# A change to a kernel

A Trainium2 kernel in raw Bass. Each change is traced through the code before it is run; then its result is given, and at the end why.

## The inputs

From the reference program:

~~~python
D_MODEL = 1024
BATCH = 1
SEQ = 512
DEPTH = 2
GRID_W = 64
CTX_LEN = 256
N_MIXERS = 2
N_MLA_LAYERS = (DEPTH + 1) // 2
N_CONV_LAYERS = DEPTH // 2
MLA_HEADS = 8
QK_NOPE = 128
QK_ROPE = 64
QK_DIM = QK_NOPE + QK_ROPE
V_DIM = 128
Q_LORA = 384
KV_LORA = 256
ROPE_FREQS = QK_ROPE // 4
ROPE_THETA = 10000.0
ATTN_SCALE = QK_DIM ** -0.5
Q_BLOCK = 128
CONV_WIDTH = 3
N_EXPERTS = 16
EC_CAPACITY = 2
D_EXPERT = 1024
EPS = 1e-6
ADA_INIT = 0.5
kernel_name = "hybrid_mla_shortconv_ecmoe_dit"
_drawn_inputs = setup_inputs
def setup_inputs(seed: int = 0) -> dict:
    key = jax.random.key(seed)
    ks = jax.random.split(key, 24)
    def nrm(k, shape, scale):
        return jax.random.normal(k, shape, jnp.float32) * scale
    return {
        "x": nrm(ks[0], (BATCH, SEQ, D_MODEL), 1.0),
        "c": nrm(ks[1], (BATCH, D_MODEL), 1.0),
        "ctx": nrm(ks[2], (BATCH, CTX_LEN, D_MODEL), 1.0),
        "c_ctx": nrm(ks[3], (D_MODEL,), 1.0),
        "norm_mix": 1.0 + nrm(ks[4], (DEPTH, D_MODEL), 0.1),
        "norm_ffn": 1.0 + nrm(ks[5], (DEPTH, D_MODEL), 0.1),
        "ada_w": nrm(ks[6], (DEPTH, D_MODEL, 6 * D_MODEL), ADA_INIT * D_MODEL ** -0.5),
        "ada_b": nrm(ks[7], (DEPTH, 6 * D_MODEL), 0.01),
        "mla_w_in": nrm(ks[8], (N_MLA_LAYERS, D_MODEL, Q_LORA + KV_LORA + QK_ROPE), D_MODEL ** -0.5),
        "mla_q_norm": 1.0 + nrm(ks[9], (N_MLA_LAYERS, Q_LORA), 0.1),
        "mla_w_qb": nrm(ks[10], (N_MLA_LAYERS, Q_LORA, MLA_HEADS * QK_DIM), Q_LORA ** -0.5),
        "mla_kv_norm": 1.0 + nrm(ks[11], (N_MLA_LAYERS, KV_LORA), 0.1),
        "mla_w_kvb": nrm(ks[12], (N_MLA_LAYERS, KV_LORA, MLA_HEADS * (QK_NOPE + V_DIM)), KV_LORA ** -0.5),
        "mla_q_gain": 1.0 + nrm(ks[13], (N_MLA_LAYERS, QK_DIM), 0.1),
        "mla_k_gain": 1.0 + nrm(ks[14], (N_MLA_LAYERS, QK_DIM), 0.1),
        "mla_w_out": nrm(ks[15], (N_MLA_LAYERS, MLA_HEADS * V_DIM, D_MODEL), (MLA_HEADS * V_DIM) ** -0.5),
        "conv_w_in": nrm(ks[16], (N_CONV_LAYERS, D_MODEL, 3 * D_MODEL), D_MODEL ** -0.5),
        "conv_w": nrm(ks[17], (N_CONV_LAYERS, CONV_WIDTH, D_MODEL), CONV_WIDTH ** -0.5),
        "conv_w_out": nrm(ks[18], (N_CONV_LAYERS, D_MODEL, D_MODEL), D_MODEL ** -0.5),
        "router_w": nrm(ks[19], (DEPTH, D_MODEL, N_EXPERTS), D_MODEL ** -0.5),
        "exp_w_gate": nrm(ks[20], (DEPTH, N_EXPERTS, D_MODEL, D_EXPERT), D_MODEL ** -0.5),
        "exp_w_up": nrm(ks[21], (DEPTH, N_EXPERTS, D_MODEL, D_EXPERT), D_MODEL ** -0.5),
        "exp_w_down": nrm(ks[22], (DEPTH, N_EXPERTS, D_EXPERT, D_MODEL), D_EXPERT ** -0.5),
    }
def setup_inputs(seed=0):
    import zlib
    import numpy as np
    out = dict(_drawn_inputs(seed))
    spreads = {}
    factors = {'ctx': 4.267,
     'ada_b': 3.113,
     'mla_q_norm': 8.0,
     'mla_kv_norm': 5.673,
     'mla_q_gain': 8.0,
     'mla_k_gain': 8.0,
     'norm_ffn': 4.217}
    for name, (base, spread) in spreads.items():
        noise = np.random.default_rng([zlib.crc32(name.encode()), seed]).standard_normal(out[name].shape)
        drawn = base * np.exp(spread * noise) if base else spread * noise
        out[name] = __import__('jax').numpy.asarray(drawn.astype(out[name].dtype))
    for name, factor in factors.items():
        out[name] = (out[name] * factor).astype(out[name].dtype)
    return out
~~~

## The kernel

This version passes the check below. Parts that the changes do not touch are left out, as marked.

~~~python
from contextlib import ExitStack
import numpy as np
import concourse.bass as bass
from concourse import mybir
F32 = mybir.dt.float32
U32 = mybir.dt.uint32
ALU = mybir.AluOpType
ACT = mybir.ActivationFunctionType
AX = mybir.AxisListType
P = 128
BANK = 512
GRID_W = 64
ROPE_THETA = 10000.0
EPS = 1e-6
EC_CAPACITY = 2
class Chain:
    def __init__(self, eng, sem):
        self.eng, self.sem, self.n = eng, sem, 0
    def link(self, ins):
        self.n = self.n + 1
        ins.then_inc(self.sem, 1)
        self.eng.wait_ge(self.sem, self.n)
# ... lines 23 to 25 left out
def build(nc, x, c, ctx, c_ctx, norm_mix, norm_ffn, ada_w, ada_b, mla_w_in, mla_q_norm, mla_w_qb,
          mla_kv_norm, mla_w_kvb, mla_q_gain, mla_k_gain, mla_w_out, conv_w_in, conv_w, conv_w_out,
          router_w, exp_w_gate, exp_w_up, exp_w_down, ident_in, rope_in, tok_in, out):
    _, T, D = x.shape
# ... lines 30 to 44 left out
    E, FF = exp_w_gate.shape[1], exp_w_gate.shape[3]
    CAP = EC_CAPACITY * T // E
    SCALE = float(QK) ** -0.5
    HALF = D // 2
    SCR = KEYS // 2
    GROUP = 4 * BANK
# ... lines 51 to 56 left out
    with es:
        def sb(name, cols, dt=F32, rows=P):
# ... lines 59 to 64 left out
        PS = es.enter_context(nc.psum_tensor("ps", [P, 8, BANK], F32))
# ... lines 66 to 73 left out
        ident = sb("ident", P)
# ... lines 75 to 212 left out
        hid, y_s, pick, tok_ids, xs, xsT = (view(small, n * BANK, BANK) for n in range(6))
# ... lines 214 to 280 left out
        def quarter(rows, q):
            lo = (q // 4) * HALF + q % 4
            return rows[:, lo:lo + HALF - 3:4]
# ... lines 284 to 292 left out
        def _(sp):
            sp.dma_start(cond_rows[0:KC, :], c.rearrange("a (k p) -> (a k) p", p=P)).then_inc(cond_in, 16)
            sp.dma_start(cond_rows[KC:2 * KC, :], c_ctx.rearrange("(k p) -> k p", p=P)).then_inc(cond_in, 16)
            sp.dma_start(ident, ident_in).then_inc(cond_in, 16)
# ... lines 297 to 305 left out
            for lo, src in vecs:
                sp.dma_start(vec_rows[lo:lo + src.shape[0], :], src).then_inc(vec_in, 16)
# ... lines 308 to 329 left out
            def load_mix_bias(L):
                sp.dma_start(gate_mix, ada_b[L:L + 1, 2 * D:3 * D].to_broadcast([P, D])).then_inc(misc_in, 16)
# ... lines 332 to 352 left out
            for h in range(2):
                sp.dma_start(rope_gain[:, h, :], (mla_q_gain, mla_k_gain)[h][:, NOPE:QK].to_broadcast([P, ROPE])).then_inc(misc_in, 16)
# ... lines 355 to 413 left out
            def load_aside(L, m, h):
# ... lines 415 to 420 left out
                else:
                    sp.dma_start(aside[m][h], rows[:, m, h * BANK:(h + 1) * BANK]).then_inc(aside_in, 16)
# ... lines 423 to 500 left out
        def _(pe):
            mm, tr = nc.tensor.matmul, nc.tensor.transpose
# ... lines 503 to 537 left out
            def ada_collect(c):
                first = GROUPS[c][0][1]
                sums = ada_part[c % 2]
                for q in range(4):
                    cols = sums[:, q * P:(q + 1) * P] if first == 0 else quarter(sums, q)
                    last = tr(PS[:, MOD_BANK[c], q * P:(q + 1) * P], cols, ident)
                if first == 2:
                    for h in range(2):
                        last = mm(PS[:, GATE_BANKS[c][h], :], ident[:, 32 * h:32 * h + 1].to_broadcast([P, P]), sums,
# ... lines 547 to 550 left out
            tr(PS[:, 7, 0:2 * KC], cond_rows[0:2 * KC, :], ident[0:2 * KC, 0:2 * KC]).then_inc(setup_T, 1)
            def x_T(t):
                pe.wait_ge(xn_in, t + 1)
                for h in range(2):
                    if t == XT - 1:
                        pe.wait_ge((inT_a, inT_d)[h], 1)
                    for q in range(4):
                        last = tr(PS[:, (2 * t + h) % 6, q * P:(q + 1) * P], rows_in[:, CT + t, (4 * h + q) * P:(4 * h + q + 1) * P], ident)
                    last.then_inc(inT, 1)
            def context_T(g):
# ... lines 561 to 565 left out
                for q in range(4):
                    m, t = 2 * g + q // 2, q % 2
                    last = tr(PS[:, 6 + g % 2, q * P:(q + 1) * P], rows_in[:, t, m * P:(m + 1) * P], ident)
                last.then_inc(inT, 1)
            def low_rank(m, parts):
# ... lines 571 to 573 left out
                for c in parts:
                    last = mm(PS[:, c, :], w_in[:, m, c * P:(c + 1) * P], hT[:, m, CX:KEYS], start=m == 0, stop=m == KC - 1)
                    if m == KC - 1:
                        last.then_inc(lat_done, 1)
            def low_rank_kr(m, bank, lo, half):
                for h in range(2):
                    last = mm(PS[64 * h:64 * h + 64, bank, 0:half], w_in[:, m, QL + KVL:LAT], hT[:, m, lo + h * half:lo + (h + 1) * half],
# ... lines 581 to 583 left out
            def kr_T(n, bank):
                for b in range((2, 1)[n]):
                    last = tr(PS[:, bank, b * P:(b + 1) * P], kr_cols[n][:, b * P:(b + 1) * P], ident)
# ... lines 587 to 592 left out
            tr(PS[:, 7, P:P + NR], vec_rows[0:NR, :], ident[0:NR, 0:NR])
            for m in range(4):
                last = tr(PS[:, 7, 2 * P + 16 * m:2 * P + 16 * m + NFR], quarter(ffn_rows[0:NFR, :], m), ident[0:NFR, 0:NFR])
# ... lines 596 to 622 left out
            for c in range(KVC):
                for m in range(KC):
                    last = mm(PS[:, 6, c * CX:(c + 1) * CX], w_in[:, m, QL + c * P:QL + (c + 1) * P], hT[:, m, 0:CX],
# ... lines 626 to 630 left out
            for t in range(XT):
                mm(PS[:, 1, t:t + 1], lat_sq[0][:, t * P:(t + 1) * P], ones, start=True, stop=True)
                last = mm(PS[:, 1, XT + t:XT + t + 1], lat_sq[QC][:, t * P:(t + 1) * P], ones, start=True, stop=True)
# ... lines 634 to 637 left out
            for t in range(CT):
                last = mm(PS[:, 0, t:t + 1], lat_sq[QC + KVC][:, t * P:(t + 1) * P], ones, start=True, stop=True)
# ... lines 640 to 657 left out
            def project(n, s, units):
# ... lines 659 to 670 left out
                if s >= XT:
                    for q in range(KVC):
                        last = mm(PS[:, b, :], kvlT[:, q, (s - XT) * P:(s - XT + 1) * P],
                                  w_kvb[:, q, n * BANK:(n + 1) * BANK], start=q == 0, stop=q == KVC - 1)
                else:
                    for q in range(QC):
                        last = mm(PS[:, b, 0:2 * QK], qlT[:, q, s * P:(s + 1) * P],
                                  w_qb[:, q, n * 2 * QK:(n + 1) * 2 * QK], start=q == 0, stop=q == QC - 1)
                last.then_inc(proj, 1)
            def turn(n, groups):
# ... lines 681 to 687 left out
                for g in groups:
# ... lines 689 to 712 left out
                    for q, src in enumerate(srcs[g]):
                        last = tr(PS[:, 4 + g % 2, q * P:(q + 1) * P], src, ident)
                    last.then_inc(trn, 1)
            def pair(i):
# ... lines 717 to 719 left out
                def scores(t):
# ... lines 721 to 724 left out
                    for j in range(2):
                        wait(pe, exp_done, 8 * i + 2 * t - 1 + j)
                        for h in range(2):
                            mm(PS[:, 2 * j + h, 0:SCR], qT[:, j, t * P:(t + 1) * P], kT[:, j, h * SCR:(h + 1) * SCR],
                               start=True, stop=False)
                    for h in range(2):
                        for j in range(2):
                            last = mm(PS[:, 2 * j + h, 0:SCR], qTr[64 * j:64 * j + 64, t * P:(t + 1) * P],
                                      kTr[64 * j:64 * j + 64, h * SCR:(h + 1) * SCR], start=False, stop=True)
                    last.then_inc(s_done, 1)
                def probs_T(t):
                    for n, (b, parts) in enumerate(PT_PARTS):
# ... lines 737 to 752 left out
                        for c, (j, q) in enumerate(parts):
                            last = tr(PS[:, b, c * P:(c + 1) * P], prob[:, j, q * P:(q + 1) * P], ident)
                        last.then_inc(pT_done, 1)
                def values(m):
# ... lines 757 to 764 left out
                    for j in range(2):
                        for q in range(NT):
                            last = mm(PS[:, 6, j * 2 * P:(j + 1) * 2 * P], kv[:, q, 256 * j + NOPE:256 * j + NOPE + VD],
# ... lines 768 to 838 left out
            def mixer_out(L):
# ... lines 840 to 846 left out
                def product(t, h, ks):
# ... lines 848 to 854 left out
                    for k in ks:
                        last = mm(PS[:, 2 * (t % 2) + h, :], mixT[L][:, k, t * P:(t + 1) * P], w_out[L][h][:, k, :],
# ... lines 857 to 859 left out
                def rows(t, h):
# ... lines 861 to 866 left out
                    for q in range(4):
                        last = tr(PS[:, 4 + h, q * P:(q + 1) * P], quarter(acc[:, t, :], 4 * h + q), ident)
                    last.then_inc(xT_ps, 1)
                def logits(t, h):
# ... lines 871 to 875 left out
                    for q in range(4):
                        k = 4 * h + q
                        last = mm(parts_at(t)[32 * q:32 * q + 32, :], router_w2[L][:, k * E:(k + 2) * E], xT[:, k * P:(k + 1) * P],
# ... lines 879 to 881 left out
                def fold_logits(t):
# ... lines 883 to 885 left out
                    mm(PS[:, 6, 2 * P:2 * P + E], lg_part, fold, start=True, stop=True).then_inc(lg_done, 1)
                def constant():
                    for q in range(4):
                        for h in range(2):
                            k = 4 * h + q
                            last = mm(PS[32 * q:32 * q + 32, 6, 3 * P:3 * P + 1], router_w2[L][:, k * E:(k + 2) * E],
                                      modv[L][1][:, 0, k, 0:1], start=h == 0, stop=h == 1)
                    last.then_inc(cst_ps, 1)
                def fold_constant():
                    pe.wait_ge(cst_ok, 3 * L + 1)
                    mm(PS[:, 6, 2 * P + E:2 * P + 2 * E], cst.to_broadcast([P, P]), fold, start=True, stop=True).then_inc(cst_ps, 1)
                def keep_clock(n):
                    for _ in range(n):
                        mm(PS[:, 2, :], ident, acc[:, 0, 0:BANK], start=True, stop=True)
                def gates_T(t):
# ... lines 901 to 903 left out
                    tr(PS[0:E, 7, 0:P], aff[:, t, :], ident).then_inc(affT_ps, 1)
# ... lines 905 to 954 left out
                    pe.wait_ge(pT_a, 8 * PAIRS)
                    pe.wait_ge(pT_d, XT * PAIRS)
                    pe.wait_ge(unit_added, UNITS)
                    pe.wait_ge(sq, XT)
                    ada_collect(PAIRS - 1)
                    ada_collect(PAIRS)
# ... lines 961 to 988 stand in the diff
                            elif m == 0 and n in SPLIT:
                                pe.wait_ge(half_in[SPLIT.index(n)], 16 * (L + 1))
                            elif m == 0 or m == 2 and n in SPLIT:
                                pe.wait_ge(slot_in[sl], 16 * loads_of(L, n))
                            for h in range(2):
                                last = mm(PS[64 * h:64 * h + 64, bank, :], lhsT[:, m * P + 64 * j:m * P + 64 * j + 64],
                                          aside[m][h] if n == ASIDE else slot_rows[sl][:, m, h * BANK:(h + 1) * BANK],
# ... lines 996 to 999 left out
                def spread_tile(e, t):
                    for h in range(2):
                        last = mm(PS[:, 4 + 2 * (t % 2) + h, :], pick[64 * h:64 * h + 64, t * P:(t + 1) * P],
                                  y_s[64 * h:64 * h + 64, :], start=True, stop=True)
# ... lines 1004 to 1008 left out
                        pe.wait_ge(pick_ok, E * L + e + 1)
                    if 2 * e + r >= 1:
                        pe.wait_ge(added[L], XT * e + 2 * r)
                    elif L == 0:
                        pe.wait_ge(gate_rows, 2)
                    spread_tile(e, 2 * r)
# ... lines 1015 to 1021 stand in the diff
                    if e >= 1:
                        spread_first(e - 1, 0)
                        spread_tile(e - 1, 1)
                        pe.wait_ge(hid_ok[L], e)
                    halves(1, xsT, 6 * e + 2)
                    if e < E - 1:
                        rows_T(e + 1)
                    if e >= 1:
                        spread_first(e - 1, 1)
                        pe.wait_ge(hidT_ok[L], e)
                    pe.wait_ge(hid_ok[L], e + 1)
                    for q in range(4):
                        last = tr(PS[:, 3, q * P:(q + 1) * P], quarter(hid, q), ident)
                    last.then_inc(hid_T[L], 1)
                    if e >= 1:
# ... lines 1037 to 1043 stand in the diff
                for t in range(XT):
                    pe.wait_ge(added[L], XT * (E - 1) + max(t - 1, 0))
                    for h in range(2):
                        last = mm(PS[:, 4 + 2 * (t % 2) + h, :], pick[64 * h:64 * h + 64, t * P:(t + 1) * P],
                                  y_s[64 * h:64 * h + 64, :], start=True, stop=True)
                    last.then_inc(spread[L], 1)
            mixer_out(0)
            experts(0)
            def conv_T(t):
                for g in range(KC):
                    last = tr(PS[:, 4 * (t // 2) + g // 2, (2 * (g % 2) + t % 2) * P:(2 * (g % 2) + t % 2 + 1) * P],
                              xnc[:, t, g * P:(g + 1) * P], ident)
                    if t % 2 and g % 2:
                        last.then_inc(inT, 1)
            def conv_product(u, q):
# ... lines 1059 to 1061 left out
                lo, hi, t0, t1 = slice(0, KC // 2), slice(KC // 2, KC), slice(0, T // 2), slice(T // 2, T)
# ... lines 1063 to 1071 left out
                        pe.wait_ge(joined, join_no(last_u, TAKES[last_q]))
                for k in range(KC // 2):
                    if n == 0 and k % 2 == 0:
                        pe.wait_ge(inT_d, MODULATED + KC + 4 + k + 2)
                    ins = mm(PS[:, bank_of(u, q), 0:T // 2], left[:, k, :], right[:, k, :], start=k == 0, stop=k == KC // 2 - 1)
                ins.then_inc(conv_mm, 1)
            def first_product(u):
# ... lines 1079 to 1087 stand in the diff
                conv_T(t)
            first_product(1)
            pe.wait_ge(inT_a, KC)
            conv_product(0, "P2")
            conv_product(1, "P2")
            for u in range(TRIPLES):
                if u >= 2:
# ... lines 1095 to 1112 left out
        def _(act):
            f = nc.scalar.activation
            own = Chain(act, act_step)
# ... lines 1116 to 1119 left out
            for t in range(XT):
# ... lines 1121 to 1123 left out
                own.link(f(junk_in, rows_in[:, j, :], ACT.Square, accum_out=stat[:, j:j + 1]))
# ... lines 1125 to 1140 left out
            for j in range(CT):
                own.link(f(junk_in, rows_in[:, j, :], ACT.Square, accum_out=stat[:, j:j + 1]))
# ... lines 1143 to 1164 left out
            def square_kr(j):
                own.link(f(junk_in[:, 0:ROPE], kraw[:, j, :], ACT.Square, accum_out=stat[:, 32 + j:33 + j]))
# ... lines 1167 to 1172 left out
            def take(n, s):
# ... lines 1174 to 1177 left out
                f(dst, PS[:, 6, 0:dst.shape[1]], ACT.Copy, scale=stat[:, r_of(s):r_of(s) + 1]).then_inc(proj_a, 1)
# ... lines 1179 to 1192 left out
            def take_T(n, g):
# ... lines 1194 to 1198 left out
                elif g == 4:
                    ins = f(kT[:, 1, 0:BANK], PS[:, 4, :], ACT.Copy)
                else:
                    ins = f(kTr[:, 0:BANK], PS[:, 4, :], ACT.Copy)
# ... lines 1203 to 1269 left out
            def router_part(L):
                def deviation(t):
                    act.wait_ge(x_new[L], nth(t, 1))
                    own.link(f(PS[:, 2 * (t % 2):2 * (t % 2) + 2, :], acc[:, t, :].rearrange("p (a b) -> p a b", a=2), ACT.Square,
# ... lines 1274 to 1321 left out
            for t in range(XT):
                act.wait_ge(added[0], XT * (E - 1) + t + 1)
                own.link(f(junk, acc[:, t, :], ACT.Square, accum_out=stat[:, t:t + 1]))
# ... lines 1325 to 1339 left out
        def _(dve):
            v = nc.vector
            own = Chain(dve, dve_step)
# ... lines 1343 to 1347 left out
            own.link(v.tensor_reduce(fold, ident.rearrange("p (g r) -> p r g", g=4)[:, 0:E, :], AX.X, ALU.add))
# ... lines 1349 to 1355 left out
            def normalize_rows(j, n):
                dve.wait_ge(std_in, n)
                own.link(v.reciprocal(stat[:, 8 + j:9 + j], stat[:, 8 + j:9 + j]))
# ... lines 1359 to 1375 left out
            own.link(v.tensor_tensor(gqk, vec[:, V_GQ:V_GQ + 1], vec[:, V_GK:V_GK + 1], ALU.mult))
            def col(lo, n, m, t=vec):
                return t[:, lo:lo + n].unsqueeze(2).to_broadcast([P, n, m])
            def first_mod(u):
                k0, nk = FIRST_TILES[u]
                ks = slice(k0, k0 + nk)
                dve.wait_ge(ada_sum, u + 1)
                bias = vec[:, V_ADA:V_ADA + 2 * KC].rearrange("p (n k) -> p n k", n=2)[:, :, ks].unsqueeze(3).to_broadcast([P, 2, nk, 2])
                v.tensor_tensor(modv[0][0][:, :, ks, :],
                                PS[:, 7, 3 * P:3 * P + 64 * nk].rearrange("p (n k r) -> p n k r", n=2, k=nk)[:, :, :, 0:2],
                                bias, ALU.add).then_inc(ada_out, 1)
                dve.wait_ge(ada_out, u + 1)
                v.scalar_tensor_tensor(out=scl[0][0][:, ks, :], in0=modv[0][0][:, 1, ks, :], scalar=1.0,
                                       in1=col(V_NM + k0, nk, 2), op0=ALU.add, op1=ALU.mult).then_inc(mod_ready, 1)
            def first_scale(u):
# ... lines 1391 to 1395 left out
                for k in range(k0, k0 + nk):
                    v.tensor_scalar(hT[:, k, CX:KEYS], hT[:, k, CX:KEYS], scl[0][0][:, k, 0:1], modv[0][0][:, 0, k, 0:1],
                                    ALU.mult, ALU.add).then_inc(inT_d, 1)
            def take_gate_rows(c):
                dve.wait_ge(misc_in, 16 * 12)
                for half in range(2):
                    row = gate_mix[:, half * BANK:(half + 1) * BANK]
                    v.tensor_tensor(row, PS[:, GATE_BANKS[c][half], :], row, ALU.add).then_inc(gate_rows, 1)
            def ada_take(c):
                dve.wait_ge(ada_sum, FIRST_LOADS + c)
                sums = PS[:, MOD_BANK[c], :].rearrange("p (q r) -> p q r", q=4)
                for g in range(4):
                    (L, n), half = GROUPS[c][g // 2], g % 2
                    m, kind = n // 3, n % 3
                    if kind < 2:
                        last = v.tensor_tensor(modv[L][m][:, kind, 4 * half:4 * half + 4, :], sums[:, :, 32 * g:32 * g + 2],
                                               col((16, V_ADA)[m == 0] + 16 * L + KC * kind + 4 * half, 4, 2, (ffn_vec, vec)[m == 0]),
                                               ALU.add)
                    elif L == 0:
                        row = gate_mix[:, half * BANK:(half + 1) * BANK]
                        last = v.tensor_tensor(row, PS[:, GATE_BANKS[c][half], :], row, ALU.add)
                last.then_inc(ada_out, 1)
                for L, n in GROUPS[c]:
                    m = n // 3
                    if n % 3 == 1:
                        dve.wait_ge(ada_out, FIRST_LOADS + c)
                        v.scalar_tensor_tensor(out=scl[L][m], in0=modv[L][m][:, 1], scalar=1.0,
                                               in1=col((0, V_NM)[m == 0] + KC * L, KC, 2, (ffn_vec, vec)[m == 0]), op0=ALU.add,
                                               op1=ALU.mult).then_inc(mod_ready, 1)
            def take_context(g):
                dve.wait_ge(inT, KC + g + 1)
                for q in range(2):
                    k = 2 * g + q
                    last = v.tensor_scalar(hT[:, k, 0:CX], PS[:, 6 + g % 2, q * CX:(q + 1) * CX],
                                           scl[0][0][:, k, 1:2], modv[0][0][:, 0, k, 1:2], ALU.mult, ALU.add)
# ... lines 1431 to 1447 left out
            def add_slice(k):
# ... lines 1449 to 1451 left out
                else:
                    dve.wait_ge(slice_added, k)
                    ins = v.scalar_tensor_tensor(out=ada_acc, in0=ada_slice[k % 3], scalar=cond_T[:, k, 0:1], in1=ada_acc,
                                                 op0=ALU.mult, op1=ALU.add)
                ins.then_inc(slice_added, 1)
            def add_squares(out, a, b):
                v.tensor_tensor(out, a, b, ALU.add).then_inc(lat_d, 1)
# ... lines 1459 to 1489 left out
            def turn_krot():
                dve.wait_ge(misc_in, 16 * 11)
                dve.wait_ge(lat_a, KRAW_CTX)
                own.link(v.tensor_tensor(krot, kraw, rope_gain[:, 1:2, :].to_broadcast([P, NT, ROPE]), ALU.mult))
# ... lines 1494 to 1499 left out
                own.link(v.tensor_tensor(tm[1], k2, cs[1], ALU.mult))
                own.link(v.tensor_tensor(r4[:, :, :, 0, :], tm[0], tm[1], ALU.subtract))
                v.tensor_tensor(tm[0], k2, cs[0], ALU.mult)
                own.link(v.tensor_tensor(tm[1], k1, cs[1], ALU.mult))
                own.link(v.tensor_tensor(r4[:, :, :, 1, :], tm[0], tm[1], ALU.add))
                v.tensor_copy(krot[:, CT:NT, :], kraw[:, CT:NT, :]).then_inc(krot_ready, 1)
                dve.wait_ge(krot_ready, 1)
            def take(n, s):
# ... lines 1508 to 1511 left out
                v.tensor_scalar(dst, PS[:, 7, 0:dst.shape[1]], stat[:, r_of(s):r_of(s) + 1], None, ALU.mult).then_inc(proj_d, 1)
            def add_part(k, half):
                cols = slice(half * GROUP // 2, (half + 1) * GROUP // 2)
                rows = part_w[k % 4][:, cols]
# ... lines 1516 to 1520 left out
                else:
                    ins = v.scalar_tensor_tensor(out=rows, in0=rows, scalar=cond_T[:, k, 0:1], in1=part_w[(k - 1) % 4][:, cols],
                                                 op0=ALU.mult, op1=ALU.add)
                if half == 1:
                    ins.then_inc(slice_added, 1)
            def add_gate(L, k):
# ... lines 1527 to 1531 left out
                else:
                    dve.wait_ge(gate_added, KC * L + k)
                    ins = v.scalar_tensor_tensor(out=gate_mix if L == 1 and k == KC - 1 else rows, in0=rows, scalar=cond_T[:, k, 0:1],
                                                 in1=gate_w[(k - 1) // 4][:, (k - 1) % 4, :], op0=ALU.mult, op1=ALU.add)
                ins.then_inc(gate_added, 1)
            def take_gate(L, bank):
                dve.wait_ge(gate_mm, L + 1)
                v.tensor_tensor(gate_ffn, PS[:, bank, :], gate_ffn, ALU.add)
            def add_unit(n):
# ... lines 1541 to 1546 left out
                else:
                    dve.wait_ge(unit_added, n)
                    ins = v.tensor_tensor(sums, PS[:, UNIT_BANK[n], :], sums, ALU.add)
# ... lines 1550 to 1552 left out
            def sum_q(n, m):
                dve.wait_ge(sq_ready, 4 * n + m + 1)
                v.tensor_reduce(smal[:, 12 + 4 * m:16 + 4 * m], sqq, AX.X, ALU.add).then_inc(ss_ready, 1)
            def turn_q(n):
                dve.wait_ge(sq_ready, 4 * n + 2)
                v.tensor_tensor(qr, qr, rope_gain[:, 0:1, :].to_broadcast([P, 8, ROPE]), ALU.mult).then_inc(qg_ready, 1)
# ... lines 1559 to 1564 left out
                own.link(v.tensor_tensor(t8[1], q5[:, :, :, 1, :], c8[1], ALU.mult))
                v.tensor_tensor(o5[:, :, :, 0, :], t8[0], t8[1], ALU.subtract).then_inc(qrot_d, 1)
            def sum_k(n, m):
                ss = smal[:, 6 * m:6 * m + 6]
                dve.wait_ge(sq_ready, 4 * n + 3 + m)
                own.link(v.tensor_reduce(ss, sqk, AX.X, ALU.add))
                v.tensor_tensor(ss.rearrange("p (t h) -> p t h", h=2), ss.rearrange("p (t h) -> p t h", h=2),
                                stat[:, 32 + 3 * m:35 + 3 * m].unsqueeze(2).to_broadcast([P, 3, 2]), ALU.add).then_inc(ss_ready, 1)
            def scale(n):
# ... lines 1574 to 1577 left out
                v.tensor_tensor(kk, kk, smal[:, 32:44].unsqueeze(2).to_broadcast([P, 2 * NT, NOPE]), ALU.mult).then_inc(kn_ready, 1)
            def scale_q():
                own.link(v.tensor_scalar(smal[:, 52:60], smal[:, 44:52], -SCALE, None, ALU.mult))
                own.link(v.tensor_scalar(smal[:, 44:52], smal[:, 44:52], SCALE, None, ALU.mult))
            def take_T(n, g):
# ... lines 1583 to 1585 left out
                elif g == 3:
                    ins = v.tensor_copy(kT[:, 0, 0:BANK], PS[:, 5, :])
                elif g == 5:
                    ins = v.tensor_copy(kT[:, :, BANK:KEYS], PS[:, 5, :].rearrange("p (a b) -> p a b", a=2))
                else:
                    ins = v.tensor_copy(kTr[:, BANK:KEYS], PS[:, 5, 0:KEYS - BANK])
                ins.then_inc(trn_d, 1)
            def pair(i):
                u = UNIT_AT[i + 1]
                ahead = i + 1 < PAIRS
                def norm(t, j):
                    dve.wait_ge(exp_done, 8 * i + 2 * t + j + 1)
                    own.link(v.reciprocal(stat[:, 70 + j:71 + j], stat[:, 68 + j:69 + j]))
                    v.tensor_scalar(prob[:, j, :], prob[:, j, :], stat[:, 70 + j:71 + j], None, ALU.mult).then_inc(p_norm, 1)
                def top(t, j):
                    if j == 0:
                        dve.wait_ge(s_done, 4 * i + t + 1)
                    own.link(v.tensor_reduce(stat[:, 66 + j:67 + j], PS[:, 2 * j:2 * j + 2, 0:SCR], AX.XY, ALU.max))
# ... lines 1604 to 1686 left out
            def router_part(L):
                A = scl[L][1]
                rows_v, rows_f, rows_d, slots_i, slots_v, tops, numbers = lists
                rows_m = rows_d
                top_v = [tops[:, n * CAP:(n + 1) * CAP] for n in range(2)]
                top_i = [numbers[:, n * CAP:(n + 1) * CAP].bitcast(U32) for n in range(2)]
                def add_mix(t, h):
                    cols = slice(h * HALF, (h + 1) * HALF)
                    row, prod = acc[:, t, cols], PS[:, 2 * (t % 2) + h, :]
                    dve.wait_ge(mo_done[L], nth(t, h))
                    if L == 0:
                        own.link(v.tensor_tensor(prod, prod, gate_mix[:, cols], ALU.mult))
                        if t == 0 and h == 0:
                            dve.wait_ge(xres_in, 16)
                    v.tensor_tensor(row, prod, row, ALU.add).then_inc(x_new[L], 1)
# ... lines 1702 to 1710 left out
                def gates(t):
                    dve.wait_ge(lg_done, XT * L + t + 1)
                    dve.wait_ge(r_ok, XT * L + t + 1)
                    own.link(v.scalar_tensor_tensor(out=lg, in0=PS[:, 6, 2 * P:2 * P + E], scalar=stat[:, 8 + t:9 + t], in1=lg_const,
                                                    op0=ALU.mult, op1=ALU.add))
                    v.tensor_reduce(stat[:, 16:17], lg, AX.X, ALU.min).then_inc(lg_neg, 1)
                def weigh(t):
                    dve.wait_ge(lg_exp, XT * L + t + 1)
                    own.link(v.reciprocal(stat[:, 19:20], stat[:, 17:18]))
# ... lines 1720 to 1723 left out
                def best(n, r0, r1):
# ... lines 1725 to 1727 left out
                    for r in range(r0, r1):
                        top = top_v[n][:, 8 * r:8 * r + 8]
                        own.link(v.max(top, now))
                        own.link(v.max_index(top_i[n][:, 8 * r:8 * r + 8], top, now))
                        if r < CAP // 8 - 1:
                            own.link(v.match_replace(now, top, now, -1.0))
                def pair_of(t):
                    return t.rearrange("p (a b) -> p a b", a=2)
                def twice(t):
                    return t.unsqueeze(1).to_broadcast([E, 2, CAP])
                dve.wait_ge(cst_ps, 2 * L + 1)
                v.tensor_copy(cst, PS[:, 6, 3 * P:3 * P + 1]).then_inc(cst_ok, 1)
                v.tensor_tensor(router[L], router[L], A[:, :, 0:1].to_broadcast([P, KC, E]), ALU.mult).then_inc(cst_ok, 1)
# ... lines 1741 to 1769 left out
                own.link(v.max(top_v[0][:, CAP - 8:CAP], affT[:, 0:2 * P]))
                weigh(2)
                take_xT(3)
                v.max_index(top_i[0][:, CAP - 8:CAP], top_v[0][:, CAP - 8:CAP], affT[:, 0:2 * P])
# ... lines 1774 to 1777 left out
                rev = slice(CAP - 1, None, -1)
                v.tensor_copy(rows_v[:, 0:CAP], top_v[0][:, rev])
                v.tensor_copy(rows_f[:, 0:CAP], top_i[0][:, rev])
                weigh(3)
                take_gates(3)
                best(1, 0, CAP // 8)
                late, early = top_v[1], rows_v[:, 0:CAP]
                v.tensor_scalar(pair_of(slots_i), twice(top_i[1]), float(2 * P), None, ALU.add)
                own.link(v.tensor_tensor(rows_m[:, 0:CAP], early, late, ALU.is_ge))
                v.copy_predicated(pair_of(slots_i), twice(rows_m[:, 0:CAP].bitcast(U32)), twice(rows_f[:, 0:CAP])).then_inc(slots_f, 1)
                v.tensor_tensor(pair_of(slots_v), twice(early), twice(late), ALU.max).then_inc(slots_f, 1)
                dve.wait_ge(slots_T, 2 * L + 1)
                v.tensor_scalar(row_no, PS[:, 7, 0:E], 2.0, half_no, ALU.mult, ALU.add).then_inc(slots_ready, 1)
                v.tensor_scalar(row_f, PS[:, 7, 0:E], 2.0, half_no, ALU.mult, ALU.add)
                dve.wait_ge(slots_T, 2 * L + 2)
                v.tensor_copy(gate_e, PS[:, 0, 0:E])
                if L == 1:
                    dve.wait_ge(misc_in, 16 * 14)
                    dve.wait_ge(gate_mm, 2)
                    own.link(v.tensor_tensor(gate_ffn, PS[:, GATE_BANK, :], gate_ffn, ALU.add))
                if L == 0:
                    ada_take(PAIRS - 1)
                    ada_take(PAIRS)
# ... lines 1801 to 1817 stand in the diff
                    else:
                        dve.wait_ge(spread[L], 2 * e)
                    v.tensor_scalar(pick, tok_ids, row_f[:, e:e + 1], None, ALU.is_equal).then_inc(pick_ok, 1)
                def add_rows(e, r):
                    dve.wait_ge(spread[L], 2 * e + r + 1)
                    for t in (2 * r, 2 * r + 1):
# ... lines 1824 to 1830 stand in the diff
                    dve.wait_ge(silu_ok, E * L + e + 1)
                    dve.wait_ge(used[L], 6 * e + 4)
                    if e >= 1:
                        dve.wait_ge(hid_T[L], e)
                    v.tensor_tensor(hid, hid, PS[:, 1, :], ALU.mult).then_inc(hid_ok[L], 1)
                    if e < E - 1:
                        modulate(e + 1)
# ... lines 1838 to 1843 left out
                    v.scalar_tensor_tensor(out=y_s, in0=PS[:, 2, :], scalar=gate_e[:, e:e + 1],
                                           in1=gate_ffn, op0=ALU.mult, op1=ALU.mult).then_inc(y_ok[L], 1)
            def add_last(L, t):
# ... lines 1847 to 1849 left out
                v.tensor_tensor(row, PS[:, b:b + 2, :], row, ALU.add).then_inc(added[L], 1)
            def normalize(t):
                dve.wait_ge(x_final, t + 1)
                own.link(v.reciprocal(stat[:, 8 + t:9 + t], stat[:, 8 + t:9 + t]))
# ... lines 1854 to 1856 left out
            def take_conv(half):
                for g in range(KC // 2):
                    dve.wait_ge(inT, 12 + 4 * half + g // 2 + 1)
                    v.tensor_scalar(hT1[:, g, half * T // 2:(half + 1) * T // 2],
                                    PS[:, 4 * half + g // 2, (g % 2) * T // 2:(g % 2 + 1) * T // 2],
                                    scl[1][0][:, g, 0:1], modv[1][0][:, 0, g, 0:1], ALU.mult, ALU.add).then_inc(inT_d, 1)
            def weight_sums(u):
# ... lines 1864 to 1869 left out
                v.tensor_tensor(S1, A21, A22, ALU.add)
                own.link(v.tensor_tensor(A21, A11, A21, ALU.subtract))
                own.link(v.tensor_tensor(S2, S1, A11, ALU.subtract))
                v.tensor_tensor(S4, A12, S2, ALU.subtract).then_inc(w_summed, 1)
            def row_sums():
                T1, T2, T4 = h_sums
                lo, hi, t0, t1 = slice(0, KC // 2), slice(KC // 2, KC), slice(0, T // 2), slice(T // 2, T)
# ... lines 1877 to 1884 left out
            def taps(u, half):
                n = tiles_of(u)[half]
                w3 = [vec[:, V_CONV + m * KC + n:V_CONV + m * KC + n + 1] for m in range(3)]
                own.link(v.tensor_scalar(zT[:, n, :], u_pad[:, half, 0:T], w3[0], None, ALU.mult))
                for m in (1, 2):
                    own.link(v.scalar_tensor_tensor(out=zT[:, n, :], in0=u_pad[:, half, m:T + m], scalar=w3[m], in1=zT[:, n, :],
                                                    op0=ALU.mult, op1=ALU.add))
            def join(u):
                m, (a, b) = PART[u % 3], tiles_of(u)
                t0, t1 = slice(0, T // 2), slice(T // 2, T)
                rows = [u_pad[:, n, 1:T + 1] if m == 2 else c_sb[:, n, :] for n in range(2)]
                prod = {q: PS[:, bank_of(u, q), 0:T // 2] for q in LATE}
                def c11():
                    dve.wait_ge(conv_mm, product_no(u, "P2"))
                    dve.wait_ge(p1_copied, u + 1)
                    v.tensor_tensor(rows[0][:, t0], prod["P2"], p1_sb[:, u % 2, :], ALU.add).then_inc(joined, 1)
# ... lines 1901 to 1904 left out
                v.tensor_tensor(u2_sb, prod["P6"], p1_sb[:, u % 2, :], ALU.add).then_inc(joined, 1)
# ... lines 1906 to 1909 left out
                v.tensor_tensor(u3_sb, prod["P7"], u2_sb, ALU.add).then_inc(joined, 1)
                dve.wait_ge(conv_mm, product_no(u, "P5"))
                dve.wait_ge(joined, join_no(u, "U3"))
                v.tensor_tensor(rows[1][:, t1], prod["P5"], u3_sb, ALU.add).then_inc(joined, 1)
                v.tensor_tensor(u4_sb, prod["P5"], u2_sb, ALU.add).then_inc(joined, 1)
# ... lines 1915 to 1919 left out
                v.tensor_tensor(rows[1][:, t0], prod["P4"], u3_sb, ALU.add).then_inc(joined, 1)
# ... lines 1921 to 1928 left out
                v.tensor_tensor(rows[0][:, t1], prod["P3"], u4_sb, ALU.add).then_inc(joined, 1)
                if m != 1:
                    dve.wait_ge(joined, join_no(u, "C12"))
                if m == 2:
                    own.link(v.tensor_tensor(rows[0], rows[0], c_sb[:, 0, :], ALU.mult))
# ... lines 1934 to 1946 left out
            for n in range(2):
                v.memset(u_pad[:, n, 0:1], 0.0)
                own.link(v.memset(u_pad[:, n, T + 1:T + 2], 0.0))
# ... lines 1950 to 1964 left out
        def _(pool):
            g = nc.gpsimd
            own = Chain(pool, pool_step)
            pool.wait_ge(krot_ready, 1)
            def pair(i):
# ... lines 1970 to 1975 left out
                own.link(g.tensor_tensor(t8[1], q5[:, :, :, 0, :], c8[1], ALU.mult))
                g.tensor_tensor(o5[:, :, :, 1, :], t8[0], t8[1], ALU.add).then_inc(qrot_p, 1)
                pool.wait_ge(rk_ready, i + 1)
                g.tensor_tensor(kr_s.rearrange("p t (h n) -> p t h n", h=2),
                                krot.unsqueeze(2).to_broadcast([P, NT, 2, ROPE]),
                                smal[:, 32:44].rearrange("p (t h) -> p t h", h=2).unsqueeze(3).to_broadcast([P, NT, 2, ROPE]),
                                ALU.mult).then_inc(krs_ready, 1)
            for i in range(PAIRS):
                pair(i)
            def experts(L):
                xn_half = xn_dram.rearrange("t (h d) -> (t h) d", h=2)
# ... lines 1987 to 1993 stand in the diff
                pool.wait_ge(xn_st0[L], 16 * XT // 2)
                pool.wait_ge(xn_st1[L], 16 * XT // 2)
                pool.wait_ge(slots_ready, L + 1)
                for e in range(E):
                    gather(e)
                    if e == 1:
                        pool.wait_ge(used[L], ASIDE + 1)
                        for h in range(2):
                            pool.dma_start(tok_ids[64 * h:64 * h + 64, :], tok_in[h:h + 1, :].to_broadcast([64, T])
# ... lines 2003 to 2021 left out
def kernel(**inputs):
# ... lines 2023 to 2026 left out
    host["ident"] = np.eye(P, dtype=np.float32)
    host["rope"] = rope_tables(host["x"].shape[1], (host["mla_q_gain"].shape[1] - P) // 4)
    host["tok"] = 2 * np.arange(host["x"].shape[1], dtype=np.float32)[None, :] + np.arange(2, dtype=np.float32)[:, None]
    arrays, args = {}, []
    for name, a in host.items():
        arrays[f"in_{name}_dram"] = a
        args.append(nc.dram_tensor(f"in_{name}_dram", a.shape, mybir.dt.from_np(a.dtype), kind="ExternalInput").ap())
    args.append(nc.dram_tensor("out_0_dram", host["x"].shape, F32, kind="ExternalOutput").ap())
# ... lines 2035 to 2037 left out
~~~

## The check

Each version is built for the chip and then run in the instruction-level simulator with its race detector on. The run must end, and the outputs must be finite and agree with the reference within bounds. A version can fail by a data race, a semaphore race, a deadlock, NaN or inf, wrong values, a read of memory that it has not written, or a refusal by the build. The simulator fills memory that was never written with NaN and refuses most reads of bytes that still belong to an earlier tile.

## Change 1, to the kernel above

~~~diff
--- before.py
+++ after.py
@@ -961,28 +961,29 @@
                 else:
                     gate_sum(1, gate_mix, GATE_BANK)
                 pe.wait_ge(sq, XT * (L + 1))
-                keep_clock((4, 8)[L])
+                keep_clock((7, 8)[L])
                 for n in range(2):
                     pe.wait_ge(slots_f, 2 * L + n + 1)
                     tr(PS[:, (7, 0)[n], 0:E], lists[3 + n], ident[0:E, 0:E]).then_inc(slots_T, 1)
-                keep_clock(4)
+                keep_clock((3, 4)[L])
             def experts(L):
                 def rows_T(e):
                     pe.wait_ge((xs_in0, xs_in1)[e % 2][L], 16 * (e // 2) + 16)
                     if e >= 1:
-                        pe.wait_ge(xs_mod[L], e + 1)
+                        pe.wait_ge(xs_mod[L], e + 3)
                     if e >= 2:
                         pe.wait_ge(y_ok[L], e - 1)
                     for q in range(4):
                         last = tr(PS[:, 2, q * P:(q + 1) * P], quarter(xs, q), ident)
-                    last.then_inc(xs_T[L], 1)
+                        if e == 0 or q == 3:
+                            last.then_inc(xs_T[L], 1)
                 def halves(bank, lhsT, n0):
                     for j in range(2):
                         n = n0 + j
                         sl = None if n == ASIDE else slot_of(L, n)
                         for m in range(4):
-                            if n == 0 and m % 2 == 0:
-                                pe.wait_ge(xs_mod[L], m // 2 + 1)
+                            if n == 0:
+                                pe.wait_ge(xs_mod[L], m + 1)
                             if n == ASIDE:
                                 if m == 0:
                                     pe.wait_ge(aside_in, 16 * 5 * (L + 1))
@@ -1015,7 +1016,7 @@
                 rows_T(0)
                 for e in range(E):
                     if e >= 1:
-                        pe.wait_ge(xs_mod[L], e + 2)
+                        pe.wait_ge(xs_mod[L], e + 4)
                     if e >= 1:
                         pe.wait_ge(silu_ok, E * L + e)
                     halves(0, xsT, 6 * e)
@@ -1037,7 +1038,7 @@
                         spread_tile(e - 1, 3)
                     pe.wait_ge(hidT_ok[L], e + 1)
                     if e < E - 1:
-                        pe.wait_ge(xs_mod[L], e + 3)
+                        pe.wait_ge(xs_mod[L], e + 5)
                     halves(2, hidT, 6 * e + 4)
                 pe.wait_ge(y_ok[L], E)
                 pe.wait_ge(pick_ok, E * L + E)
@@ -1079,9 +1080,14 @@
                 sl = CONV_SLOT[PART[u % 3], u // 6]
                 pe.wait_ge(slot_in[sl], 16 * conv_loads(sl))
                 conv_product(u, "P1")
+            def entry_clock(bank, n):
+                mm(PS[:, bank, 0:n], ident, y_s[:, 0:n], start=True, stop=True)
+            entry_clock(2, BANK)
             for t in (0, 1):
                 pe.wait_ge(xn_in, NT + t + 1)
                 conv_T(t)
+            entry_clock(4, BANK)
+            entry_clock(4, BANK // 2)
             first_product(0)
             for t in (2, 3):
                 pe.wait_ge(xn_in, NT + t + 1)
@@ -1801,17 +1807,22 @@
                     dve.wait_ge(mod_ready, FIRST_LOADS + 3)
             def experts(L):
                 A, B = scl[L][1], modv[L][1]
+                def modulate_first():
+                    for q in range(4):
+                        dve.wait_ge(xs_T[L], q + 1)
+                        for h in range(2):
+                            k, cols = 4 * h + q, slice(q * P + h * CAP, q * P + (h + 1) * CAP)
+                            last = v.tensor_scalar(xsT[:, cols], PS[:, 2, cols], A[:, k, 0:1], B[:, 0, k, 0:1], ALU.mult, ALU.add)
+                        last.then_inc(xs_mod[L], 1)
                 def modulate(e):
-                    dve.wait_ge(xs_T[L], e + 1)
+                    dve.wait_ge(xs_T[L], e + 4)
                     a = A[:, :, 0].rearrange("p (h q) -> p q h", h=2)
                     b = B[:, 0, :, 0].rearrange("p (h q) -> p q h", h=2)
                     rows_m = xsT.rearrange("p (q h m) -> p q h m", q=4, h=2)
                     rows_s = PS[:, 2, :].rearrange("p (q h m) -> p q h m", q=4, h=2)
-                    for part in (slice(0, 2), slice(2, 4)) if e == 0 else (slice(0, 4),):
-                        shape = [P, part.stop - part.start, 2, CAP]
-                        own.link(v.tensor_tensor(rows_m[:, part], rows_s[:, part], a[:, part, :].unsqueeze(3).to_broadcast(shape), ALU.mult))
-                        v.tensor_tensor(rows_m[:, part], rows_m[:, part], b[:, part, :].unsqueeze(3).to_broadcast(shape), ALU.add
-                                        ).then_inc(xs_mod[L], 1)
+                    shape = [P, 4, 2, CAP]
+                    own.link(v.tensor_tensor(rows_m, rows_s, a.unsqueeze(3).to_broadcast(shape), ALU.mult))
+                    v.tensor_tensor(rows_m, rows_m, b.unsqueeze(3).to_broadcast(shape), ALU.add).then_inc(xs_mod[L], 1)
                 def pick_rows(e):
                     if e == 0:
                         dve.wait_ge(tok_ok, 16 * 2 * (L + 1))
@@ -1824,7 +1835,7 @@
                         row = acc[:, t, :].rearrange("p (a b) -> p a b", a=2)
                         b = 4 + 2 * (t % 2)
                         v.tensor_tensor(row, PS[:, b:b + 2, :], row, ALU.add).then_inc(added[L], 1)
-                modulate(0)
+                modulate_first()
                 for e in range(E):
                     if e >= 1:
                         add_rows(e - 1, 0)
@@ -1987,7 +1998,7 @@
                 def gather(e):
                     s = e % 2
                     if e >= 1:
-                        pool.wait_ge(xs_T[L], e)
+                        pool.wait_ge(xs_T[L], e + 3)
                     g.indirect_dma_start(out=xs, out_offset=None, in_=xn_half,
                                          in_offset=bass.IndirectOffsetOnAxis(ap=row_no[:, e:e + 1], axis=0)
                                          ).then_inc((xs_in0, xs_in1)[s][L], 16)
~~~

### Trace

1. The diff, hunk by hunk.
- `mixer_out`: `keep_clock` counts become 7/8, then 3/4; target PSUM bank 2.
- `rows_T`: the `xs_mod` wait moves from e+1 to e+3; for e == 0 each of the four transposes into bank 2 increments `xs_T`.
- `halves`: n == 0 waits for `xs_mod` m+1 at every m.
- PE `experts` loop: `xs_mod` waits move from e+2 and e+3 to e+4 and e+5.
- Conv entry: `entry_clock` matmuls into bank 2 (512 columns), then bank 4 (512 and 256), reading `ident` and `y_s`.
- DVE: new `modulate_first` reads bank 2 by quarters, writes `xsT` and increments `xs_mod` four times. `modulate(e)` waits `xs_T` e+4 and handles the whole tile.
- Pool: `gather(e)` waits `xs_T` e+3.

2. `keep_clock`. The L = 0 total was 4+4 = 8 and is now 7+3 = 10; L = 1 stays at 8+4. The matmuls read `acc[:, 0, 0:BANK]` and write bank 2 behind the same `pe.wait_ge(sq, XT * (L + 1))`. aside, the DVE reads of the slot transposes use banks 7 and 0. `rows_T(0)` later overwrites bank 2 on the same queue, and the Trainium skill (TensorE page) says MATMULs start and complete in program order. This closes.

3. `xs_T` counts. `rows_T(0)` gives 4, `rows_T(1)` gives 5, and `rows_T(e)` ends at e+4. `modulate(1)` waits for 5, `modulate(8)` for 12 and `modulate(15)` for 19. `gather(1)` waits for 4, the whole of `rows_T(0)`; `gather(2)` waits for 5 and `gather(15)` for 18, the end of `rows_T(14)`. The counts agree, so `xs` is not overwritten before its transposes end.

4. `xs_mod` counts. `modulate_first` gives 4 and `modulate(e)` ends at e+4. `rows_T(1)` waits for 4, so bank 2 has been read in full before its next write. `halves(0, xsT, 6)` waits for 5, the end of `modulate(1)`. At e = 0 the wait before `halves(2, hidT, 4)` is 5, again `modulate(1)`, whose bank 2 read must end before the y product lands there. At e = 14 that wait is 19 = 15+4, and e = 15 skips it. No deadlock follows: `modulate(e + 1)` stands in the DVE loop after `hid_ok`, and `rows_T(e + 1)` precedes that wait on PE, as before.

5. Does `halves` read `xsT` too early? CAP = 2·512/16 = 64. Quarter q is written at q·128..q·128+63 (h = 0) and q·128+64..q·128+127 (h = 1). PE reads `lhsT[:, m * P + 64 * j:...]`, and at n = 0 it waits for m+1, the increment after quarter m. n = 1 follows on the same queue, with 4 already reached. The increment sits on the second of two VectorE instructions; the first goes ahead on a strict FIFO queue, and by the VectorE page the next op does not start until the pipe empties. The channel index also matches: `quarter(xs, q)` starts at (q//4)·HALF + q%4, and with token half-rows in `xs` the h half pairs with k = 4h+q, as in the old `rearrange("p (h q) -> p q h", h=2)`. Values hold.

6. Operands of `modulate_first`: one PSUM tensor input, two [P, 1] fp32 pointer scalars in SBUF, an SBUF output of the same 64 columns. These are legal on VectorE. `A` and `B` were read by the old code at the same point.

7. Who else touches bank 2 while `modulate_first` reads it? PE issues:
`last = tr(PS[:, 2, q * P:(q + 1) * P], quarter(xs, q), ident)` and, for e == 0, `last.then_inc(xs_T[L], 1)` after each q, with no wait between the four.
DVE does `dve.wait_ge(xs_T[L], q + 1)` and then reads `PS[:, 2, cols]`.
At q = 0, `xs_T` = 1 releases DVE to read columns 0..63 and 64..127. At that moment PE holds transposes q = 1, 2, 3, writing columns 128..511 of the same bank over the same 128 partitions. Only the read of quarter 3 has all four transposes before it.

8. Could something order these after all? The bytes are disjoint, so no byte is raced over. The bank is still one: 512 fp32 columns make the 2 KiB bank, and every quadrant is shared. PE waits on no DVE semaphore between q = 0 and q = 3. The first `xs_mod` wait stands in `halves(0, xsT, 0)`, after `rows_T(0)` has been issued in full. The Trainium skill's PSUM page says that a TensorE write and a VectorE read of one bank × quadrant at once raise `PSUM_COLLISION`, disjoint columns included, and tells kernels to guard by bank × quadrant. Before the change the sole `xs_T` increment followed q = 3, so the bank was quiet when DVE began. The new increments remove that ordering. This is a finding.

9. Later tiles: for e ≥ 1 only q == 3 increments, so `modulate(e)` starts after all four transposes. The fault occurs at e = 0 for L = 0 and again for L = 1.

10. `entry_clock(2, BANK)`. `experts(0)` has `pe.wait_ge(y_ok[L], E)`, so DVE has finished reading bank 2 and writing `y_s`. `conv_T(0)` then overwrites bank 2 on the PE queue. `y_s` is a view of `small`; whether something refills those bytes during conv entry, ordered only after `spread`, lies in left-out lines.

11. `entry_clock(4, ...)`. The last spread loop puts tile 2 in banks 4 and 5, and `add_last` reads them. PE's last wait there, at t = 3, is `XT * (E - 1) + 2`, covering tiles 0 and 1 only. The next waits are `xn_in` NT+1 and NT+2, for rows 0 and 1. Before the change, the next use of bank 4 was `conv_T(2)`, behind NT+3. Whether `add_last(0, 2)` precedes the normalization of tile 1 on DVE is in left-out lines, so this is a possible second race and no more. `conv_T(0)` and `conv_T(1)` fill banks 0 to 3, so `take_conv(0)` does not meet bank 4.

12. Weighing. Counts, values and operand rules hold, and no cycle of waits appears. The fault met first is in `experts(0)`: transposes 1 to 3 write PSUM bank 2 with nothing ordering them against DVE's reads of quarters 0 to 2. It is missing on every schedule. The bank 4 write at conv entry comes later and is only possible. The forecast is a data race of the PSUM bank kind; the doubt is whether the detector compares banks or only bytes here.

Verdict before the run: it fails with a data race (chance of passing: 36 in 100).

### Result

The version failed with a data race.

~~~text
PsumBankConflict: PSUM bank conflict (core 0): DVE READ(ps) and the earlier PE WRITE(ps) both use PSUM bank 2, partitions 0-31, and nothing orders them: the earlier instruction is PE instruction #1175 and engine DVE is only synchronized with PE instructions through #1172.
Prior Instruction I-2261 :  PE Matmult out=[dt.float32@ps_set+1408:[[4096, 128], [1, 128]]] in=[dt.float32@ident_set:[[128, 128], [1, 128]], dt.float32@small_set+2051:[[3072, 128], [4, 128]]] start_tensor_calc=True stop_tensor_calc=True is_transpose=True tile_size=(128, 128) tile_position=(0, 0)  update:S[xs_T0]++1
Current Instruction I-7361 : DVE TensorScalarPtr wait:S[xs_T0]>=1 out=[dt.float32@small_set+2560:[[3072, 128], [1, 64]]] in=[dt.float32@ps_set+1024:[[4096, 128], [1, 64]], dt.float32@scl0f_set:[[16, 128], [1, 1]], dt.float32@mod0f_set:[[32, 128], [1, 1]]] op0=AluOpType.mult reverse0=False op1=AluOpType.add reverse1=False apply_transpose=False is_tensor_scalar_addr=False is_scalar_tensor_tensor=False is_tensor_tensor_scan=False negate_second_output=False 
~~~

## Trying a fix

Steps 7 and 8 found it: #1175 is transpose q = 3 (1408 = 1024 + 384), while `xs_T0` >= 1 covers PE only through #1172. DVE must wait for 4. Step 11's unguarded bank 4 gets a wait for tile 2's add.

~~~diff
--- before.py
+++ after.py
@@ -1087,4 +1087,5 @@
                 pe.wait_ge(xn_in, NT + t + 1)
                 conv_T(t)
+            pe.wait_ge(added[0], XT * E - 1)
             entry_clock(4, BANK)
             entry_clock(4, BANK // 2)
@@ -1810,5 +1811,5 @@
                 def modulate_first():
                     for q in range(4):
-                        dve.wait_ge(xs_T[L], q + 1)
+                        dve.wait_ge(xs_T[L], 4)
                         for h in range(2):
                             k, cols = 4 * h + q, slice(q * P + h * CAP, q * P + (h + 1) * CAP)
~~~

All four transposes now precede every DVE read of bank 2, and `rows_T(1)` still waits for `xs_mod` 4. Every count stays, and PE still starts `halves` quarter by quarter. The wait for 63 adds needs only spreads already issued, so a cycle is unlikely. The remaining doubt is `y_s`, which `entry_clock` reads late: a refill of those bytes in left-out lines could race. Chance of passing: 77 in 100.

The patched version passed the check.

The run confirms that waiting for 4 ends the bank 2 conflict; the patched version was not run on a chip. The patch cures the fault. It gives up DVE's quarter reads beside the remaining first transposes, and keeps `xs_mod` per quarter for PE. "Step 11's unguarded bank 4" guesses at left-out lines: that step called the race only possible. The added wait was not tested alone, so its need is unproven.

## Why change 1 failed

The deciding rule is that nothing may leave two engines unordered on one PSUM bank × quadrant, whatever columns each touches. The Trainium skill's PSUM page states it, and the message reports a case of it in bank 2, partitions 0-31, with disjoint columns. Before the change, the single increment after the last transpose of `rows_T(0)` protected these lines.

A chip would be exposed too. That page says overlap raises `PSUM_COLLISION` with mostly wrong reads. Whether these instructions overlap in time was not run.

The trace in hindsight. The forecast was right. Step 7 decided it, with step 8 naming the bank × quadrant rule.

Step 5 is false in "the next op does not start until the pipe empties": the VectorE page adds that an op that is not held starts earlier, and that the DRAIN is no data-visibility fence.

Step 11's "the next use of bank 4 was `conv_T(2)`" rests on left-out lines: `first_product(0)` comes first, and `bank_of` is not printed.

The result settles step 12's doubt: the checker compares banks. The patched version keeps the `entry_clock` lines, so the checker accepts the reads of `y_s` that step 10 doubted. It adds a wait before bank 4, so its pass leaves step 11's doubt open.

To carry over. When a change splits one semaphore increment into several so that a reader on another engine can start on part of a PSUM bank, check which writes to the same bank × quadrant the producer still has pending at each increment. Disjoint columns do not help; a wait for the last of those writes does, and so does a separate bank or quadrant.
